# A change to a kernel

A Trainium2 kernel in Tile. Each change is traced through the code before it is run; then its result is given, and at the end why.

## The inputs

From the reference program:

~~~python
D_MODEL = 1024
BATCH = 1
SEQ = 1024
DEPTH = 2
ATTN_HEADS = 8
ATTN_KV_HEADS = 2
ATTN_HEAD_DIM = D_MODEL // ATTN_HEADS
ATTN_WIDTH = ATTN_HEADS * ATTN_HEAD_DIM
ATTN_KV_WIDTH = ATTN_KV_HEADS * ATTN_HEAD_DIM
ATTN_ROT_DIM = ATTN_HEAD_DIM // 4
IDX_HEADS = 8
IDX_DIM = 64
IDX_ROT_DIM = IDX_DIM // 4
INDEX_TOPK = 256
Q_BLOCK = 128
ROPE_THETA = 500000.0
GDN_HEADS = 8
GDN_DK = 128
GDN_DV = 128
GDN_QK_WIDTH = GDN_HEADS * GDN_DK
GDN_WIDTH = GDN_HEADS * GDN_DV
GDN_QKV_WIDTH = 2 * GDN_QK_WIDTH + GDN_WIDTH
CONV_K = 4
CHUNK = 64
N_BRANCH = 2
NORM_EPS = 1e-6
IN_SPLITS = [
    ATTN_WIDTH,
    ATTN_KV_WIDTH,
    ATTN_KV_WIDTH,
    ATTN_WIDTH,
    IDX_HEADS * IDX_DIM,
    IDX_DIM,
    IDX_HEADS,
    GDN_QKV_WIDTH,
    GDN_WIDTH,
    GDN_HEADS,
    GDN_HEADS,
    N_BRANCH * D_MODEL,
]
IN_COLS = sum(IN_SPLITS)
IN_SPLIT_IDX = [sum(IN_SPLITS[:i + 1]) for i in range(len(IN_SPLITS) - 1)]
kernel_name = "hybrid_dsa_gated_deltanet_parallel"
def setup_inputs(seed: int = 0) -> dict:
    key = jax.random.key(seed)
    ks = jax.random.split(key, 12)
    x = jax.random.normal(ks[0], (BATCH, SEQ, D_MODEL), jnp.float32)
    positions = jnp.broadcast_to(jnp.arange(SEQ, dtype=jnp.int32), (BATCH, SEQ))
    norm_gain = 1.0 + 0.02 * jax.random.normal(ks[1], (DEPTH, D_MODEL), jnp.float32)
    w_in = jax.random.normal(ks[2], (DEPTH, D_MODEL, IN_COLS), jnp.float32) * D_MODEL ** -0.5
    conv_w = jax.random.normal(ks[3], (DEPTH, CONV_K, GDN_QKV_WIDTH), jnp.float32) * CONV_K ** -0.5
    a_log = jnp.log(jax.random.uniform(ks[4], (DEPTH, GDN_HEADS), jnp.float32, 1.0, 16.0))
    dt = jnp.exp(jax.random.uniform(ks[5], (DEPTH, GDN_HEADS), jnp.float32,
                                    math.log(1e-3), math.log(1e-1)))
    dt_bias = dt + jnp.log(-jnp.expm1(-dt))
    gdn_norm_gain = 1.0 + 0.02 * jax.random.normal(ks[6], (DEPTH, GDN_DV), jnp.float32)
    idx_k_gain = 1.0 + 0.02 * jax.random.normal(ks[7], (DEPTH, IDX_DIM), jnp.float32)
    w_out = jax.random.normal(ks[8], (DEPTH, D_MODEL, D_MODEL), jnp.float32) * D_MODEL ** -0.5
    final_gain = 1.0 + 0.02 * jax.random.normal(ks[9], (D_MODEL,), jnp.float32)
    return {"x": x, "positions": positions, "norm_gain": norm_gain, "w_in": w_in,
            "conv_w": conv_w, "a_log": a_log, "dt_bias": dt_bias,
            "gdn_norm_gain": gdn_norm_gain, "idx_k_gain": idx_k_gain,
            "w_out": w_out, "final_gain": final_gain}
def setup_inputs(seed=0):
    import zlib
    import numpy as np
    out = dict(_drawn_inputs(seed))
    spreads = {}
    factors = {'norm_gain': 3.334, 'gdn_norm_gain': 6.059, 'idx_k_gain': 8.0, 'final_gain': 2.848}
    for name, (base, spread) in spreads.items():
        noise = np.random.default_rng([zlib.crc32(name.encode()), seed]).standard_normal(out[name].shape)
        drawn = base * np.exp(spread * noise) if base else spread * noise
        out[name] = __import__('jax').numpy.asarray(drawn.astype(out[name].dtype))
    for name, factor in factors.items():
        out[name] = (out[name] * factor).astype(out[name].dtype)
    return out
~~~

## The kernel

This version passes the check below. Parts that the changes do not touch are left out, as marked.

~~~python
import math
from contextlib import ExitStack
import numpy as np
import concourse.bass as bass
import concourse.tile as tile
from concourse import mybir
from concourse._compat import with_exitstack
import concourse._compat as _compat
def _warn_once_fixed(msg, *args, **kwargs):
    kwargs.pop("level", None)
_compat.warn_once_per_call_stack = _warn_once_fixed
_compat.log.warn_once_per_call_stack = _warn_once_fixed
try:
    bass.log.warn_once_per_call_stack = _warn_once_fixed
except Exception:
    pass
F32 = mybir.dt.float32
F32R = mybir.dt.float32r
F16 = mybir.dt.float16
BF16 = mybir.dt.bfloat16
I32 = mybir.dt.int32
AF = mybir.ActivationFunctionType
OP = mybir.AluOpType
AX = mybir.AxisListType
PSUM = bass.MemoryType.PSUM
DRAM = bass.MemoryType.DRAM
P = 128
S = 1024
D = 1024
T = S // P
KT = D // P
HEADS = 8
KVH = 2
GROUP = HEADS // KVH
IDXH = 8
IDXD = 64
TOPK = 256
EPS = 1e-6
THETA = 500000.0
C_Q, C_K, C_V, C_ZA, C_IDX, C_QKVB, C_ZB, C_BETA, C_GA, C_GB = (
    0, 1024, 1280, 1536, 2560, 3144, 6216, 7240, 7256, 8280)
IDXW = 600
BIG = 3.0e38
MASKED = -1.0e30
SEL = list(range(TOPK // P, T))
SEL_STAGES = [([7], [6]), ([5, 2], [4, 3])]
SEL_ROOM = max(sum((t + 1) * P for t in a + b) for a, b in SEL_STAGES)
def ap(t, offset, dims):
    return bass.AP(tensor=t.tensor, offset=t.offset + offset, ap=dims)
class Trunk:
    def __init__(self, ctx, tc, args):
        self.tc, self.nc = tc, tc.nc
        (self.x, self.positions, self.norm_gain, self.w_in, self.conv_w, self.a_log, self.dt_bias,
         self.gdn_gain, self.idx_gain, self.w_out, self.final_gain, self.out) = args
        self.depth = self.w_in.shape[0]
        self.const = ctx.enter_context(tc.tile_pool(name="const", bufs=1))
        self.dram = ctx.enter_context(tc.tile_pool(name="scratch", bufs=1, space=DRAM))
        self.psum = ctx.enter_context(tc.tile_pool(name="psum", bufs=2, space=PSUM))
        self.act = ctx.enter_context(tc.tile_pool(name="act", bufs=1))
        self.small = ctx.enter_context(tc.tile_pool(name="small", bufs=2))
    def big(self):
        return self.psum.tile([P, 1024], F32, name="big", bufs=2)
    def tr(self):
        return self.psum.tile([P, 512], F32, name="tr", bufs=2)
    def rsqrt(self, v, n):
        nc = self.nc
        y = self.small.tile([P, n], F32, name="rs_y")
        t = self.small.tile([P, n], F32, name="rs_t")
        yi = y.bitcast(I32)
        nc.vector.tensor_scalar(yi, v.bitcast(I32), 1, None, op0=OP.logical_shift_right)
        nc.vector.tensor_scalar(yi, yi, -1.0, float(0x5F3759DF), op0=OP.mult, op1=OP.add)
        for _ in range(3):
            nc.vector.tensor_mul(t, y, y)
            nc.vector.scalar_tensor_tensor(t, t, -0.5, v, op0=OP.mult, op1=OP.mult)
            nc.vector.scalar_tensor_tensor(y, t, 1.5, y, op0=OP.add, op1=OP.mult)
        return y
    def split(self, hi, lo, src):
        self.nc.scalar.copy(hi, src)
        self.nc.vector.tensor_sub(lo, src, hi.bitcast(F32))
    def constants(self):
        nc, c = self.nc, self.const
        self.ident = c.tile([P, P], F32, name="ident")
        nc.gpsimd.memset(self.ident, 0.0)
        nc.gpsimd.affine_select(self.ident, self.ident, pattern=[[-1, P]], compare_op=OP.not_equal, fill=1.0,
                                base=0, channel_multiplier=1)
        self.ones = c.tile([P, 1], F32, name="ones")
        nc.gpsimd.memset(self.ones, 1.0)
        def tri(name, fill_in, fill_out, cm, step, base, dtype=F32):
            m = c.tile([P, P], dtype, name=name)
            nc.gpsimd.memset(m, fill_in)
            nc.gpsimd.affine_select(m, m, pattern=[[step, P]], compare_op=OP.is_ge, fill=fill_out, base=base,
                                    channel_multiplier=cm)
            return m
        self.tri_in = tri("tri_in", 1.0, 0.0, -1, 1, 0)
        self.tri_out = tri("tri_out", 1.0, 0.0, 1, -1, -1)
        self.tri_mid = c.tile([P, P], F32, name="tri_mid")
        nc.vector.tensor_copy(self.tri_mid[64:], self.tri_in[64:])
        nc.vector.tensor_scalar(self.tri_mid[:64], self.tri_out[:64], -1.0, None, op0=OP.mult)
        self.mask_ji = tri("mask_ji", 0.0, MASKED, -1, 1, 0)
        self.causal_sel = tri("causal_sel", BIG, -BIG, 1, -1, 0)
        self.causal01 = c.tile([P, 2 * P], BF16, name="causal01")
        nc.gpsimd.memset(self.causal01, 0.0)
        nc.gpsimd.affine_select(self.causal01[:, P:], self.causal01[:, P:], pattern=[[-1, P]],
                                compare_op=OP.is_ge, fill=MASKED, base=0, channel_multiplier=1)
        self.xinit = c.tile([P, 8, 32], F32, name="xinit")
        nc.gpsimd.memset(self.xinit, 0.0)
        for q in range(4):
            nc.gpsimd.affine_select(self.xinit[32 * q:32 * q + 32], self.xinit[32 * q:32 * q + 32],
                                    pattern=[[1, 8], [-1, 32]], compare_op=OP.not_equal, fill=1.0, base=8 * q,
                                    channel_multiplier=0)
        self.rope_tables()
        self.feat, self.ig, self.nexpa, self.dtb = [], [], [], []
        for l in range(self.depth):
            rows = c.tile([P, P], F32, name=f"rows{l}")
            nc.sync.dma_start(out=rows[0:96], in_=self.conv_w[l].rearrange("j (t c) -> (j t) c", c=P))
            nc.sync.dma_start(out=rows[96:104], in_=self.norm_gain[l].rearrange("(t c) -> t c", c=P))
            nc.sync.dma_start(out=rows[104:105], in_=self.gdn_gain[l][None, :])
            pt = self.tr()
            nc.tensor.transpose(pt[:, :105], rows[:105], self.ident[:105, :105])
            f = c.tile([P, 105], F32, name=f"feat{l}")
            nc.vector.tensor_copy(f, pt[:, :105])
            nc.vector.tensor_scalar(f[:, 104:105], f[:, 104:105], 0.25, None, op0=OP.mult)
            self.feat.append(f)
            g = c.tile([P, IDXD], F32, name=f"ig{l}")
            nc.sync.dma_start(out=g, in_=ap(self.idx_gain[l], 0, [[0, P], [1, IDXD]]))
            self.ig.append(g)
            al = c.tile([P, 8], F32, name=f"al{l}")
            nc.sync.dma_start(out=al, in_=ap(self.a_log[l], 0, [[0, P], [1, 8]]))
            nc.scalar.activation(al, al, AF.Exp)
            nc.vector.tensor_scalar(al, al, -1.0, None, op0=OP.mult)
            self.nexpa.append(al)
            db = c.tile([P, 8], F32, name=f"db{l}")
            nc.sync.dma_start(out=db, in_=ap(self.dt_bias[l], 0, [[0, P], [1, 8]]))
            self.dtb.append(db)
    def rope_tables(self):
        nc, c = self.nc, self.const
        rot_a, rot_i = 32, 16
        freqs = np.concatenate([
            np.float32(THETA) ** (-np.arange(0, r, 2, dtype=np.float32) / np.float32(r)) for r in (rot_a, rot_i)
        ]).astype(np.float32)
        n = len(freqs)
        self.cos = c.tile([P, T, n], F32, name="cos")
        self.sin = c.tile([P, T, n], F32, name="sin")
        with self.tc.tile_pool(name="rope", bufs=1) as w:
            pos_i = w.tile([P, T], I32, name="pos_i")
            nc.sync.dma_start(out=pos_i, in_=self.positions.rearrange("b (t p) -> p (b t)", p=P))
            pos = w.tile([P, T], F32, name="pos")
            nc.vector.tensor_copy(pos, pos_i)
            inv = w.tile([P, n], F32, name="inv")
            for i, f in enumerate(freqs):
                nc.gpsimd.memset(inv[:, i:i + 1], float(f))
            r = w.tile([P, T, n], F32, name="r")
            nc.vector.tensor_mul(r, pos[:, :, None].to_broadcast([P, T, n]), inv[:, None, :].to_broadcast([P, T, n]))
            k = w.tile([P, T, n], F32, name="k")
# ... lines 155 to 162 left out
            t = w.tile([P, T, n], F32, name="t")
# ... lines 164 to 171 left out
    def rope(self, pool, v, tok, which, heads):
        nc = self.nc
        sl, half = which
        nt = tok.stop - tok.start
        shape = [P, nt, heads, half]
        co = self.cos[:, tok, None, sl].to_broadcast(shape)
        si = self.sin[:, tok, None, sl].to_broadcast(shape)
        x1, x2 = v[..., 0:half], v[..., half:2 * half]
        a = pool.tile(shape, F32, name="rope_a", bufs=2)
        b = pool.tile(shape, F32, name="rope_b", bufs=2)
# ... lines 182 to 187 left out
    def norm_stats(self, pool, xs, ssq):
        for t in range(T):
            junk = pool.tile([P, D], F32, name="sq_junk", bufs=2)
            self.nc.scalar.activation(junk, xs[t], AF.Square, accum_out=ssq[:, t:t + 1])
    def make_h(self, l, pool, xs):
        nc = self.nc
        ht = [self.act.tile([P, KT, S], F32R, name=n) for n in ("hi_t", "lo_t")]
        for t in range(T):
            ssq = self.small.tile([P, 1], F32, name="n_ssq")
            junk = pool.tile([P, D], F32, name="sq_junk", bufs=2)
            nc.scalar.activation(junk, xs[t], AF.Square, accum_out=ssq)
            nc.vector.tensor_scalar(ssq, ssq, 1.0 / D, EPS, op0=OP.mult, op1=OP.add)
            rstd = self.rsqrt(ssq, 1)
            hn = pool.tile([P, D], F32, name="hn", bufs=2)
            nc.vector.tensor_scalar(hn, xs[t], rstd, None, op0=OP.mult)
            for half in range(2):
# ... lines 204 to 207 left out
                g = pool.tile([P, 4, P], F32, name="hg", bufs=2)
                gain = self.feat[l][:, 96 + 4 * half:100 + 4 * half, None].to_broadcast([P, 4, P])
                nc.vector.tensor_mul(g, pt.rearrange("p (k t) -> p k t", k=4), gain)
                ks = slice(4 * half, 4 * half + 4)
                ts = slice(t * P, (t + 1) * P)
                self.split(ht[0][:, ks, ts], ht[1][:, ks, ts], g)
        return ht
    def w_tiles(self, pool, srcs, n, bufs):
        nc = self.nc
        raw = pool.tile([P, 512], F32, name="w_raw", bufs=3)
        for o, w, a in srcs:
            dst = raw[:, o:o + w]
            if len(a.shape) == 3:
                dst = dst.rearrange("p (k c) -> p k c", k=a.shape[1])
            nc.sync.dma_start(out=dst, in_=a)
        hi = pool.tile([P, 512], F32R, name="w_hi", bufs=bufs)
        lo = pool.tile([P, 512], F32R, name="w_lo", bufs=bufs)
        self.split(hi[:, :n], lo[:, :n], raw[:, :n])
        return hi, lo
    def proj_tokens(self, pool, w, pieces, act, evac, bufs=10):
        nc = self.nc
# ... lines 229 to 244 left out
    def proj_feat(self, pool, w, c0, act, bufs=4):
# ... lines 246 to 251 left out
        for k in range(KT):
            cs = slice((k % 4) * P, (k % 4 + 1) * P)
            for i, (a, b) in enumerate(((0, 0), (0, 1), (1, 0))):
                for half in range(2):
                    hs = slice(half * 512, half * 512 + 512)
                    nc.tensor.matmul(acc[:, hs], ws[k // 4][a][:, cs], act[b][:, k, hs], start=k == 0 and i == 0,
                                     stop=k == KT - 1 and i == 2)
        return acc
    def token_phase(self, l, ht):
        nc, tc = self.nc, self.tc
        w = self.w_in[l]
        dr = self.dram
        self.qs = dr.tile([S, D], F32, name="qs")
        self.ks = dr.tile([S, 256], F32, name="ks")
        self.vs = dr.tile([S, 256], F32, name="vs")
        self.scs = {t: dr.tile([P, (t + 1) * P], F32, name=f"sc{t}") for t in SEL}
        with tc.tile_pool(name="tok", bufs=1) as p:
            raw = p.tile([P, T, IDXW], F32, name="idx_raw")
            for i in range(2):
                pieces = [(C_IDX, 300)] if i == 0 else [(C_IDX + 300, 284), (C_BETA, 16)]
                self.proj_tokens(p, w, pieces, ht, lambda t, a, i=i: nc.scalar.copy(raw[:, t, 300 * i:300 * i + 300], a))
            self.decays(l, p, raw)
            self.index_scores(l, p, raw)
            def evac(t, a, chunk):
                st = p.tile([P, 512], F32, name="stage", bufs=3)
                nc.scalar.copy(st, a)
                rows = slice(t * P, (t + 1) * P)
                heads = 4 if chunk < 2 else 2
                v = st[:, :heads * P].rearrange("p (o h d) -> p o h d", o=1, d=P)
                self.rope(p, v, slice(t, t + 1), self.rope_a, heads)
                if chunk < 2:
                    nc.sync.dma_start(out=self.qs[rows, chunk * 512:chunk * 512 + 512], in_=st)
                else:
                    nc.sync.dma_start(out=self.ks[rows], in_=st[:, :256])
                    nc.sync.dma_start(out=self.vs[rows], in_=st[:, 256:])
            for ch in range(3):
                self.proj_tokens(p, w, [(512 * ch, 512)], ht, lambda t, a, ch=ch: evac(t, a, ch))
    def decays(self, l, p, raw):
        nc = self.nc
        sm = self.small
        shape = [P, T, 8]
        mk = lambda n: sm.tile(shape, F32, name=n, bufs=1)
        self.beta = mk("beta")
        nc.scalar.activation(self.beta, raw[:, :, 584:592], AF.Exp, scale=-1.0)
        nc.vector.tensor_scalar(self.beta, self.beta, 1.0, None, op0=OP.add)
        nc.vector.reciprocal(self.beta, self.beta)
        z, u, w1, d, q = (mk(f"sp_{i}") for i in range(5))
        nc.vector.tensor_add(z, raw[:, :, 592:600], self.dtb[l][:, None, :].to_broadcast(shape))
        nc.vector.tensor_scalar(u, z, -1.0, None, op0=OP.mult)
# ... lines 301 to 311 left out
        nc.vector.tensor_add(w1, w1, d)
        g = mk("g")
        nc.vector.scalar_tensor_tensor(g, z, 0.0, w1, op0=OP.max, op1=OP.add)
        nc.vector.tensor_mul(g, g, self.nexpa[l][:, None, :].to_broadcast(shape))
        g2 = g.rearrange("p t h -> p (t h)")
        pt = self.tr()
        for i, m in enumerate((self.tri_in, self.tri_out, self.tri_mid)):
            nc.tensor.matmul(pt[:, 64 * i:64 * i + 64], m, g2, start=True, stop=True)
        self.egc, self.egs, self.ngm = mk("egc"), mk("egs"), mk("ngm")
        f = lambda t: t.rearrange("p t h -> p (t h)")
        nc.scalar.activation(f(self.egc), pt[:, 0:64], AF.Exp)
# ... lines 323 to 325 left out
        for i, m in enumerate((self.tri_mid, self.tri_in)):
            pr = self.tr()
            nc.tensor.matmul(pr[:64, :P], g2, m, start=True, stop=True)
            row = sm.tile([64, P], F32, name=f"row{i}", bufs=1)
            nc.vector.tensor_copy(row, pr[:64, :P])
            scr = self.dram.tile([T, 8, P], F32, name=f"rows{i}")
            nc.sync.dma_start(out=scr.rearrange("t h c -> (t h) c"), in_=row)
            self.rows.append(scr)
    def index_scores(self, l, p, raw):
        nc = self.nc
        shape = [P, T, 8]
        wi = self.small.tile(shape, F32, name="w_idx", bufs=1)
        nc.vector.tensor_scalar(wi, raw[:, :, 576:584], IDXH ** -0.5 * IDXD ** -0.5, None, op0=OP.mult)
        kd = p.tile([P, T, 2, IDXD], F32, name="kd")
        kn = kd[:, :, 0, :]
        sq = p.tile([P, T, IDXD], F32, name="k_sq")
        kr = raw[:, :, 512:576]
        nc.vector.tensor_mul(sq, kr, kr)
        ssq = self.small.tile([P, T], F32, name="k_ssq")
        nc.vector.tensor_reduce(ssq, sq, axis=AX.X, op=OP.add)
        nc.vector.tensor_scalar(ssq, ssq, 1.0 / IDXD, EPS, op0=OP.mult, op1=OP.add)
        r = self.rsqrt(ssq, T)
        kshape = [P, T, IDXD]
        nc.vector.tensor_mul(kn, kr, r[:, :, None].to_broadcast(kshape))
# ... lines 350 to 352 left out
        kh = p.tile([P, S], F32R, name="k_hi")
        kl = p.tile([P, S], F32R, name="k_lo")
# ... lines 355 to 363 left out
        for t in SEL:
            qd = p.tile([P, IDXH, 2, IDXD], F32, name="qd", bufs=2)
            src = raw[:, t, 0:512].rearrange("p (h d) -> p h d", d=IDXD)
            nc.gpsimd.tensor_copy(qd[:, :, 0, :], src)
            nc.gpsimd.tensor_copy(qd[:, :, 1, :], src)
            qi = p.tile([P, IDXH, P], F32R, name="qi", bufs=2)
            for half in range(2):
                pt = self.tr()
                for i in range(4):
                    nc.tensor.transpose(pt[:, i * P:(i + 1) * P], qd[:, 4 * half + i].rearrange("p a d -> p (a d)"),
                                        self.ident)
                dst = qi[:, 4 * half:4 * half + 4, :].rearrange("p h t -> p (h t)")
# ... lines 376 to 378 left out
            sc = p.tile([P, S], F32, name="sc", bufs=2)
            for h in range(IDXH):
# ... lines 381 to 385 left out
                rel = p.tile([P, S], F32, name="relu", bufs=2)
# ... lines 387 to 394 left out
    def select(self, p):
        self.masks = {t: self.dram.tile([P, (t + 1) * P], BF16, name=f"mask{t}") for t in SEL}
        for on_dve, on_act in SEL_STAGES:
            yield from self.select_stage(p, on_dve + on_act, len(on_dve))
    def select_stage(self, p, blocks, n_dve):
        nc = self.nc
        nb = len(blocks)
        room = p.tile([P, SEL_ROOM], F32, name="scores", bufs=1)
# ... lines 403 to 408 left out
        mk = lambda n, dt=F32: self.small.tile([P, 4], dt, name=n, bufs=1)[:, :nb]
        cnt, sgn, tau, dec = mk("t_cnt"), mk("t_sgn"), mk("t_tau"), mk("t_dec", I32)
        bits, cand, neg, ncand = mk("t_bits", I32), mk("t_cand", I32), mk("t_neg", I32), mk("t_ncand", I32)
        f = lambda a, i: a[:, i:i + 1].bitcast(F32)
        def count(i, thr, op):
            junk = p.tile([P, S], F16, name="t_junk", bufs=1)
            nc.vector.tensor_scalar(junk[:, :sc[i].shape[1]], sc[i], thr, 0.0, op0=op, op1=OP.add,
                                    accum_out=cnt[:, i:i + 1])
# ... lines 417 to 424 left out
        for b in range(30, -1, -1):
            nc.vector.tensor_scalar(cand, bits, 1 << b, None, op0=OP.bitwise_or)
            nc.vector.tensor_scalar(ncand[:, n_dve:], cand[:, n_dve:], -2 ** 31, None, op0=OP.bitwise_xor)
            for i in range(n_dve, nb):
                n = sc[i].shape[1]
                junk = p.tile([P, S], F16, name="t_junk2", bufs=1)
# ... lines 431 to 440 left out
            yield
        lo, far = mk("t_lo", I32), mk("t_far", I32)
        nc.vector.tensor_scalar(lo, bits, 0xFFFF, None, op0=OP.bitwise_and)
        nc.vector.tensor_scalar(lo, lo, 1.0, None, op0=OP.add)
        nc.vector.tensor_scalar(far, bits, 0x7FFF0000, None, op0=OP.bitwise_and)
        nc.vector.tensor_scalar(cand, lo, 0x10000, None, op0=OP.bitwise_and)
        nc.vector.tensor_tensor(far, far, cand, op=OP.add)
        nc.vector.tensor_scalar(lo, lo, 0xFFFF, None, op0=OP.bitwise_and)
        nc.vector.tensor_tensor(far, far, lo, op=OP.bitwise_or)
        nc.vector.tensor_scalar(lo, neg, 31, None, op0=OP.logical_shift_left)
        nc.vector.tensor_tensor(far, far, lo, op=OP.bitwise_or)
        up, step = mk("t_up", I32), mk("t_step", I32)
        nc.vector.tensor_tensor(step, far, bits, op=OP.bitwise_xor)
        nc.vector.tensor_scalar(lo, neg, -1.0, None, op0=OP.mult)
        nc.vector.tensor_tensor(lo, lo, step, op=OP.bitwise_and)
        nc.vector.tensor_tensor(bits, bits, lo, op=OP.bitwise_xor)
        nc.vector.tensor_tensor(up, bits, step, op=OP.bitwise_xor)
        yield
        for i in range(nb):
            count(i, f(up, i), OP.is_ge)
        nc.vector.tensor_scalar(dec, cnt, float(TOPK), None, op0=OP.is_ge)
        nc.vector.tensor_scalar(dec, dec, -1.0, None, op0=OP.mult)
        nc.vector.tensor_tensor(dec, dec, step, op=OP.bitwise_and)
        nc.vector.tensor_tensor(bits, bits, dec, op=OP.bitwise_xor)
        yield
        for i in range(nb):
            count(i, f(bits, i), OP.is_gt)
        rest = mk("t_rest")
        nc.vector.tensor_scalar(rest, cnt, -1.0, float(TOPK), op0=OP.mult, op1=OP.add)
        yield
        for i, t in enumerate(blocks):
            n = (t + 1) * P
            thr = f(bits, i)
            eq = p.tile([P, S], F16, name="t_junk", bufs=1)
            run = p.tile([P, S], F16, name="t_run", bufs=1)
            nc.vector.tensor_scalar(eq[:, :n], sc[i], thr, None, op0=OP.is_equal)
            nc.vector.tensor_tensor_scan(run[:, :n], eq[:, :n], eq[:, :n], 0.0, op0=OP.add, op1=OP.bypass)
            nc.vector.scalar_tensor_tensor(eq[:, :n], run[:, :n], rest[:, i:i + 1], eq[:, :n], op0=OP.is_gt,
                                           op1=OP.mult)
            nc.vector.scalar_tensor_tensor(run[:, :n], sc[i], thr, eq[:, :n], op0=OP.is_lt, op1=OP.max)
            msk = p.tile([P, S], BF16, name="t_junk", bufs=1)
            nc.vector.tensor_scalar(msk[:, :n], run[:, :n], MASKED, None, op0=OP.mult)
            nc.sync.dma_start(out=self.masks[t], in_=msk[:, :n])
            yield
    def gated(self, l, wp, p, ht, cz, cg, name):
        nc = self.nc
        w = self.w_in[l]
        z = self.proj_feat(wp, w, cz, ht)
        th = p.tile([P, S], F32, name="th", bufs=1)
        nc.scalar.activation(th, z, AF.Tanh, scale=0.5)
        b = p.tile([P, S], F32, name=name, bufs=1)
        nc.vector.scalar_tensor_tensor(b, th, 1.0, z, op0=OP.add, op1=OP.mult)
        g = self.proj_feat(wp, w, cg, ht)
        th = p.tile([P, S], F32, name="th", bufs=1)
        nc.scalar.activation(th, g, AF.Tanh, scale=0.5)
        nc.vector.scalar_tensor_tensor(b, th, 1.0, b, op0=OP.add, op1=OP.mult)
        return b
    def feature_phase(self, l, ht):
        nc, tc = self.nc, self.tc
        self.ya = self.dram.tile([HEADS, P, S], F32, name="ya_gate")
        self.yb = self.dram.tile([HEADS, P, S], F32, name="yb")
        with tc.tile_pool(name="feat_w", bufs=1) as wp, tc.tile_pool(name="feat", bufs=1) as p:
            xt = []
            for i in range(2):
                a = p.tile([P, T, P], F32, name=f"xt{i}")
                nc.gpsimd.memset(a, 0.0)
                if i == 0:
                    xf = p.tile([P, T, 64], F32, name="xf")
                    nc.gpsimd.memset(xf, 0.0)
                xt.append((a, xf))
            sel = self.select(p)
            def background(n):
                for _ in range(n):
                    next(sel, None)
            for h in range(HEADS):
                self.gdn_head(l, wp, p, ht, h, xt[h % 2], background)
            for _ in sel:
                pass
            for f in range(HEADS):
                b = self.gated(l, wp, p, ht, C_ZA + f * P, C_GA + f * P, "gate")
                nc.sync.dma_start(out=self.ya[f], in_=b)
    def gdn_head(self, l, wp, p, ht, h, xt, background):
        nc = self.nc
        w = self.w_in[l]
        feat = self.feat[l]
        XT, XF = xt
        kf = p.tile([P, S], F32, name="kf", bufs=2)
        qf = p.tile([P, S], F32, name="qf", bufs=1)
        vv = p.tile([P, S], F32, name="vv", bufs=1)
        for base, dst in ((1024, kf), (0, qf), (2048, vv)):
            ct = (base + h * P) // P
            cw = lambda j: feat[:, 24 * j + ct:24 * j + ct + 1]
            ps = self.proj_feat(wp, w, C_QKVB + base + h * P, ht)
            xp = p.tile([P, S + 4], F32, name="xp", bufs=1)
            nc.gpsimd.memset(xp[:, 0:4], 0.0)
            nc.scalar.copy(xp[:, 4:], ps)
            nc.scalar.activation(dst, ps, AF.Copy, scale=cw(3))
            for j in range(3):
                nc.vector.scalar_tensor_tensor(dst, xp[:, 1 + j:1 + j + S], cw(j), dst, op0=OP.mult, op1=OP.add)
            th = p.tile([P, S], F32, name="th", bufs=1)
            nc.scalar.activation(th, dst, AF.Tanh, scale=0.5)
            nc.vector.scalar_tensor_tensor(dst, th, 1.0, dst, op0=OP.add, op1=OP.mult)
            background(2)
        pss = self.tr()
        for i, src in enumerate((kf, qf)):
            sq = p.tile([P, S], F32, name="th", bufs=1)
            nc.scalar.activation(sq, src, AF.Square)
            for c in range(T):
                nc.tensor.matmul(pss[:, 8 * i + c:8 * i + c + 1], sq[:, c * P:(c + 1) * P], self.ones, start=True, stop=True)
        sm = self.small
        v16 = sm.tile([P, 16], F32, name="g_v16")
        nc.vector.tensor_scalar(v16, pss[:, :16], 1.0, 4 * EPS, op0=OP.mult, op1=OP.add)
        rr = self.rsqrt(v16, 16)
        rk, rq = rr[:, 0:8], rr[:, 8:16]
        mk = lambda n: sm.tile([P, T], F32, name=n)
        beta, egc, egs, ngm = (a[:, :, h] for a in (self.beta, self.egc, self.egs, self.ngm))
        br, nc_, nce, rq2 = mk("g_br"), mk("g_nc"), mk("g_nce"), mk("g_rq2")
        nc.vector.tensor_mul(br, beta, rk)
        nc.vector.scalar_tensor_tensor(nc_, br, -1.0, rk, op0=OP.mult, op1=OP.mult)
        nc.vector.tensor_mul(nce, nc_, egc)
        nc.vector.tensor_scalar(br, br, 0.5, None, op0=OP.mult)
        nc.vector.tensor_scalar(rq, rq, P ** -0.5, None, op0=OP.mult)
        nc.vector.tensor_mul(rq2, rq, rq)
        ptc = self.tr()
        nc.tensor.transpose(ptc[:T, :P], nc_, self.ident)
        crow = sm.tile([T, P], F32, name="g_crow")
        nc.scalar.copy(crow, ptc[:T, :P])
        cscr = self.dram.tile([T * 4, 32], F32, name="cscr", bufs=2)
        nc.sync.dma_start(out=cscr.rearrange("(t b) i -> t (b i)", b=4), in_=crow)
        ccomp = sm.tile([P, 32], F32, name="g_ccomp")
        for q in range(4):
            nc.sync.dma_start(out=ccomp[32 * q:32 * q + 32], in_=cscr)
        E = p.tile([P, T, P], F32, name="wide", bufs=1)
        nc.sync.dma_start(out=E, in_=ap(self.rows[0], h * P, [[0, P], [8 * P, T], [1, P]]))
        nc.vector.tensor_add(E, E, self.mask_ji[:, None, :].to_broadcast([P, T, P]))
        for c in range(T):
            nc.scalar.activation(E[:, c], E[:, c], AF.Exp, bias=ngm[:, c:c + 1])
        qd = p.tile([P, T, P], F32, name="qdec", bufs=2)
        nc.sync.dma_start(out=qd, in_=ap(self.rows[1], h * P, [[0, P], [8 * P, T], [1, P]]))
        nc.scalar.activation(qd, qd, AF.Exp)
        egt = mk("g_egt")
        nc.vector.tensor_copy(egt, qd[:, :, P - 1])
        nc.vector.tensor_mul(qd, qd, qf.rearrange("p (c t) -> p c t", c=T))
        kdec = p.tile([P, T, P], F32, name="kdec", bufs=2)
        vb = p.tile([P, T, P], F32, name="vb", bufs=2)
        for src, dst, col in ((kf, kdec, egs), (vv, vb, br)):
            for half in range(2):
                pt = self.tr()
                for i in range(4):
                    c = 4 * half + i
                    nc.tensor.transpose(pt[:, i * P:(i + 1) * P], src[:, c * P:(c + 1) * P], self.ident)
                cs = slice(4 * half, 4 * half + 4)
                nc.vector.tensor_mul(dst[:, cs], pt.rearrange("p (c d) -> p c d", c=4),
                                     col[:, cs, None].to_broadcast([P, 4, P]))
        H = p.tile([P, T, P], F32, name="H", bufs=1)
        A = p.tile([P, T, P], F32, name="A", bufs=2)
        for c in range(0, T, 2):
            pg = self.tr()
            for i in range(2):
                cs = slice((c + i) * P, (c + i + 1) * P)
                for j, a in enumerate((kf, qf)):
                    o0 = 256 * i + P * j
                    nc.tensor.matmul(pg[:, o0:o0 + P], kf[:, cs], a[:, cs], start=True, stop=True)
            pg4 = pg.rearrange("p (c a i) -> p c a i", c=2, a=2)
            nc.vector.tensor_mul(H[:, c:c + 2], pg4[:, :, 0], E[:, c:c + 2])
            nc.vector.tensor_mul(A[:, c:c + 2], pg4[:, :, 1], E[:, c:c + 2])
        self.inverse(p, H, nc_, ccomp, XT, XF)
        background(2)
        o = p.tile([P, T, P], F32, name="o", bufs=1)
        osq = sm.tile([P, T], F32, name="g_osq")
        st = None
        for c in range(T):
            cs = slice(c * P, (c + 1) * P)
            if st is None:
                r = vb[:, c]
            else:
                pk = self.psum.tile([P, P], F32, name="ch", bufs=1)
                nc.tensor.matmul(pk, kf[:, cs], st, start=True, stop=True)
                r = p.tile([P, P], F32, name="g_r", bufs=2)
                nc.vector.scalar_tensor_tensor(r, pk, nce[:, c:c + 1], vb[:, c], op0=OP.mult, op1=OP.add)
            pu = self.psum.tile([P, P], F32, name="ch", bufs=1)
            nc.tensor.matmul(pu, XT[:, c], r, start=True, stop=True)
            u = p.tile([P, P], F32, name="g_u", bufs=2)
            nc.vector.tensor_copy(u, pu)
            if c < T - 1:
                pn = self.psum.tile([P, P], F32, name="ch", bufs=1)
                nc.tensor.matmul(pn, kdec[:, c], u, start=True, stop=True)
                new = p.tile([P, P], F32, name="g_s", bufs=2)
                if st is None:
                    nc.vector.tensor_copy(new, pn)
                else:
                    nc.vector.scalar_tensor_tensor(new, st, egt[:, c:c + 1], pn, op0=OP.mult, op1=OP.add)
            po = self.psum.tile([P, P], F32, name="oc", bufs=1)
            if st is not None:
                nc.tensor.matmul(po, qd[:, c], st, start=True, stop=False)
            nc.tensor.matmul(po, A[:, c], u, start=st is None, stop=True)
            junk = p.tile([P, P], F32, name="g_junk", bufs=1)
            nc.scalar.activation(junk, po, AF.Square, accum_out=osq[:, c:c + 1])
            nc.scalar.copy(o[:, c], po)
            st = new
        background(2)
        b = self.gated(l, wp, p, ht, C_ZB + h * P, C_GB + h * P, "gate")
        ms = mk("g_ms")
        nc.vector.tensor_mul(ms, osq, rq2)
        nc.vector.tensor_scalar(ms, ms, 1.0 / P, EPS, op0=OP.mult, op1=OP.add)
        rs = self.rsqrt(ms, T)
        nc.vector.tensor_mul(rs, rs, rq)
        nc.vector.tensor_mul(o, o, rs[:, :, None].to_broadcast([P, T, P]))
        for half in range(2):
            pt = self.tr()
            for i in range(4):
                nc.tensor.transpose(pt[:, i * P:(i + 1) * P], o[:, 4 * half + i], self.ident)
            bs = b[:, half * 512:half * 512 + 512]
            nc.vector.scalar_tensor_tensor(bs, pt, feat[:, 104:105], bs, op0=OP.mult, op1=OP.mult)
        nc.sync.dma_start(out=self.yb[h], in_=b)
    def inverse(self, p, H, nc_, ccomp, XT, XF):
        nc = self.nc
        hs = self.dram.tile([T, 4, 32, 32], F32, name="hscr", bufs=2)
        for b in range(4):
            bs = slice(32 * b, 32 * b + 32)
            nc.sync.dma_start(out=hs[:, b].rearrange("c j i -> j c i"), in_=H[bs, :, bs])
        ln = p.tile([P, 32, 32], F32, name="wide", bufs=1)
        for q in range(4):
            nc.sync.dma_start(out=ln[32 * q:32 * q + 32], in_=hs.rearrange("c b j i -> (c b) j i"))
        nc.vector.tensor_mul(ln, ln, ccomp[:, None, :].to_broadcast([P, 32, 32]))
        nc.vector.memset(ln.rearrange("p j i -> p (j i)")[:, 0:1024:33], 1.0)
        X = p.tile([P, 8, 32], F32, name="xc", bufs=1)
        nc.vector.tensor_copy(X, self.xinit)
        for i in range(1, 32):
            tmp = p.tile([P, 8, 32], F32, name="xtmp", bufs=1)
            nc.vector.tensor_mul(tmp[:, :, :i + 1], X[:, :, :i + 1],
                                 ln[:, None, :i + 1, i].to_broadcast([P, 8, i + 1]))
            nc.vector.tensor_reduce(X[:, :, i], tmp[:, :, :i + 1], axis=AX.X, op=OP.add)
        xs = self.dram.tile([4, T, 4, 8, 32], F32, name="xscr", bufs=2)
        nc.sync.dma_start(out=xs.rearrange("q c b k i -> (q c b) (k i)"), in_=X.rearrange("p k i -> p (k i)"))
        for b in range(4):
            for q in range(4):
                r0 = 32 * b + 8 * q
                nc.sync.dma_start(out=XT[r0:r0 + 8, :, 32 * b:32 * b + 32],
                                  in_=xs[q, :, b].rearrange("c k i -> k c i"))
        for b in range(3):
            bs = slice(32 * b, 32 * b + 32)
            co = 32 if b == 1 else 0
            nc.vector.transpose(XF[bs, :, co:co + 32], XT[bs, :, bs])
        ncb = lambda sl, n: nc_[sl, :, None].to_broadcast([sl.stop - sl.start, T, n])
        y2 = p.tile([P, T, 32], F32, name="y2", bufs=1)
        for b in (0, 2):
            k, m = slice(32 * b, 32 * b + 32), slice(32 * b + 32, 32 * b + 64)
            py = self.tr()
            for c in range(T):
                nc.tensor.matmul(py[m, 32 * c:32 * c + 32], H[k, c, m], XF[k, c, 0:32], start=True, stop=True)
            nc.vector.tensor_mul(y2[m], py[m, :256].rearrange("p (c i) -> p c i", c=T), ncb(m, 32))
        for b in (0, 2):
            k, m = slice(32 * b, 32 * b + 32), slice(32 * b + 32, 32 * b + 64)
            pz = self.tr()
            for c in range(T):
                nc.tensor.matmul(pz[k, 32 * c:32 * c + 32], y2[m, c], XT[m, c, m], start=True, stop=True)
            nc.scalar.copy(XT[k, :, m], pz[k, :256].rearrange("p (c i) -> p c i", c=T))
        m = slice(32, 64)
        pw = self.tr()
        for c in range(T):
            nc.tensor.matmul(pw[m, 32 * c:32 * c + 32], XT[m, c, m], y2[m, c], start=True, stop=True)
        nc.scalar.copy(XF[m, :, 0:32], pw[m, :256].rearrange("p (c i) -> p c i", c=T))
        k, m = slice(0, 64), slice(64, 128)
        py = self.tr()
        for c in range(T):
            nc.tensor.matmul(py[m, 64 * c:64 * c + 64], H[k, c, m], XF[k, c], start=True, stop=True)
        y3 = p.tile([P, T, 64], F32, name="y3", bufs=1)
        nc.vector.tensor_mul(y3[m], py[m].rearrange("p (c i) -> p c i", c=T), ncb(m, 64))
        pz = self.tr()
        for c in range(T):
            nc.tensor.matmul(pz[k, 64 * c:64 * c + 64], y3[m, c], XT[m, c, m], start=True, stop=True)
        nc.scalar.copy(XT[k, :, m], pz[k].rearrange("p (c i) -> p c i", c=T))
    def attention(self, l):
        nc, tc = self.nc, self.tc
        scale = P ** -0.5
        mx = [self.act.tile([P, KT, S], F32R, name=n) for n in ("hi_t", "lo_t")]
        with tc.tile_pool(name="att", bufs=1) as p:
            kt = [p.tile([P, KVH, S], F32R, name=n) for n in ("kt_hi", "kt_lo")]
            vt = [p.tile([P, T, 256], F32R, name=n) for n in ("vt_hi", "vt_lo")]
            with tc.tile_pool(name="att_load", bufs=1) as lp:
                vraw = lp.tile([P, T, 256], F32, name="raw")
                nc.sync.dma_start(out=vraw, in_=self.vs.rearrange("(t p) c -> p t c", p=P))
                self.split(vt[0], vt[1], vraw)
                kraw = lp.tile([P, T, 256], F32, name="raw")
# ... lines 726 to 734 left out
            for t in range(T):
                n = (t + 1) * P
                ts = slice(t * P, (t + 1) * P)
                qraw = p.tile([P, D], F32, name="qraw", bufs=2)
                nc.sync.dma_start(out=qraw, in_=self.qs[ts])
                ga = p.tile([P, HEADS, P], F32, name="ga", bufs=2)
                nc.sync.dma_start(out=ga, in_=self.ya[:, :, ts].rearrange("h p t -> p h t"))
                yb = p.tile([P, HEADS, P], F32, name="yb_t", bufs=2)
                nc.sync.dma_start(out=yb, in_=self.yb[:, :, ts].rearrange("h p t -> p h t"))
                if t in SEL:
                    mask = p.tile([P, S], BF16, name="mask", bufs=2)
# ... lines 746 to 748 left out
                for g in range(KVH):
                    qt = [p.tile([P, GROUP, P], F32R, name=nm, bufs=2) for nm in ("qt_hi", "qt_lo")]
# ... lines 751 to 756 left out
                    pr = p.tile([P, GROUP, S], F32, name="pr", bufs=2)
                    for i in range(GROUP):
# ... lines 759 to 764 left out
                        mval = self.small.tile([P, 1], F32, name="a_max", bufs=4)
                        row = pr[:, i, :n]
                        nc.vector.tensor_tensor_reduce(row, ps[:, :n], mask[:, :n], 1.0, -BIG, OP.add, OP.max, mval)
                        nmax = self.small.tile([P, 1], F32, name="a_nmax", bufs=4)
                        nc.vector.tensor_scalar(nmax, mval, -scale, None, op0=OP.mult)
                        den = self.small.tile([P, 1], F32, name="a_den", bufs=4)
# ... lines 771 to 773 left out
                    po = self.psum.tile([P, 512], F32, name="oc", bufs=1)
                    for j in range(t + 1):
# ... lines 776 to 778 left out
                        pth = p.tile([P, 512], F32R, name="pt_hi", bufs=3)
                        ptl = p.tile([P, 512], F32R, name="pt_lo", bufs=3)
# ... lines 781 to 785 left out
                    mix = p.tile([P, GROUP, P], F32, name="mix", bufs=2)
# ... lines 787 to 789 left out
                    self.split(mx[0][:, hs, ts], mx[1][:, hs, ts], mix)
        return mx
    def run(self):
        nc, tc = self.nc, self.tc
        self.constants()
        xscr = self.dram.tile([S, D], F32, name="xscr_layer")
        src = self.x.rearrange("b s d -> (b s) d")
        with tc.tile_pool(name="first", bufs=1) as p:
            xs = []
            for t in range(T):
                a = p.tile([P, D], F32, name="x", bufs=T)
                nc.sync.dma_start(out=a, in_=src[t * P:(t + 1) * P])
                xs.append(a)
            ht = self.make_h(0, p, xs)
        for l in range(self.depth):
            self.token_phase(l, ht)
            self.feature_phase(l, ht)
            mx = self.attention(l)
            with tc.tile_pool(name="outp", bufs=1) as p:
                xs = []
                for t in range(T):
                    a = p.tile([P, D], F32, name="x", bufs=T)
                    nc.sync.dma_start(out=a, in_=src[t * P:(t + 1) * P])
                    xs.append(a)
                def evac(t, a, ch):
                    s = xs[t][:, ch * 512:ch * 512 + 512]
                    nc.vector.tensor_add(s, s, a)
                for ch in range(2):
                    self.proj_tokens(p, self.w_out[l], [(512 * ch, 512)], mx, lambda t, a, ch=ch: evac(t, a, ch))
                if l + 1 < self.depth:
                    for t in range(T):
                        nc.sync.dma_start(out=xscr[t * P:(t + 1) * P], in_=xs[t])
                    src = xscr
                    ht = self.make_h(l + 1, p, xs)
                else:
                    self.finish(p, xs)
    def finish(self, p, xs):
        nc = self.nc
        out = self.out.rearrange("b s d -> (b s) d")
        fgain = p.tile([P, D], F32, name="fgain")
        nc.sync.dma_start(out=fgain, in_=ap(self.final_gain, 0, [[0, P], [1, D]]))
        for t in range(T):
            ssq = self.small.tile([P, 1], F32, name="n_ssq")
            junk = p.tile([P, D], F32, name="sq_junk", bufs=2)
            nc.scalar.activation(junk, xs[t], AF.Square, accum_out=ssq)
            nc.vector.tensor_scalar(ssq, ssq, 1.0 / D, EPS, op0=OP.mult, op1=OP.add)
            rstd = self.rsqrt(ssq, 1)
            y = p.tile([P, D], F32, name="hn", bufs=2)
            nc.vector.scalar_tensor_tensor(y, xs[t], rstd, fgain, op0=OP.mult, op1=OP.mult)
            nc.sync.dma_start(out=out[t * P:(t + 1) * P], in_=y)
@with_exitstack
def kernel_body(ctx, tc, *args):
    Trunk(ctx, tc, args).run()
_INS = ["x", "positions", "norm_gain", "w_in", "conv_w", "a_log", "dt_bias", "gdn_norm_gain", "idx_k_gain",
        "w_out", "final_gain"]
_OUTS = [((1, S, D), "float32")]
def kernel(**inputs):
# ... lines 847 to 850 left out
    for name in _INS:
        a = np.ascontiguousarray(inputs[name])
        arrays[f"in_{name}_dram"] = a
        args.append(nc.dram_tensor(f"in_{name}_dram", a.shape, mybir.dt.from_np(a.dtype), kind="ExternalInput").ap())
    for i, (shape, dtype) in enumerate(_OUTS):
        args.append(nc.dram_tensor(f"out_{i}_dram", shape, mybir.dt.from_np(np.dtype(dtype)),
# ... lines 857 to 859 left out
    r = _run(nc, [arrays], core_ids=[0])
    return r.results[0]["out_0_dram"]
~~~

## The check

Each version is built for the chip and then run in the instruction-level simulator with its race detector on. The run must end, and the outputs must be finite and agree with the reference within bounds. A version can fail by a data race, a semaphore race, a deadlock, NaN or inf, wrong values, a read of memory that it has not written, or a refusal by the build. The simulator fills memory that was never written with NaN and refuses most reads of bytes that still belong to an earlier tile. Tile gives a tile its slot at its first write; tiles of one tag take their slots in the order in which the code first writes them, while other ready work may be reordered; a deadlock over slots is found when the kernel is built.

## Change 1, to the kernel above

~~~diff
--- before.py
+++ after.py
@@ -512,14 +512,20 @@
             def background(n):
                 for _ in range(n):
                     next(sel, None)
-            for h in range(HEADS):
-                self.gdn_head(l, wp, p, ht, h, xt[h % 2], background)
+            heads = {}
+            for h in range(HEADS + 1):
+                if h:
+                    self.gdn_chunks(p, heads[h - 1], background)
+                if h < HEADS:
+                    heads[h] = self.gdn_front(l, wp, p, ht, h, xt[h % 2], background)
+                if h:
+                    self.gdn_finish(l, wp, p, ht, heads.pop(h - 1))
             for _ in sel:
                 pass
             for f in range(HEADS):
                 b = self.gated(l, wp, p, ht, C_ZA + f * P, C_GA + f * P, "gate")
                 nc.sync.dma_start(out=self.ya[f], in_=b)
-    def gdn_head(self, l, wp, p, ht, h, xt, background):
+    def gdn_front(self, l, wp, p, ht, h, xt, background):
         nc = self.nc
         w = self.w_in[l]
         feat = self.feat[l]
@@ -606,6 +612,10 @@
             nc.vector.tensor_mul(A[:, c:c + 2], pg4[:, :, 1], E[:, c:c + 2])
         self.inverse(p, H, nc_, ccomp, XT, XF)
         background(2)
+        return dict(h=h, kf=kf, qd=qd, kdec=kdec, vb=vb, A=A, XT=XT, nce=nce, egt=egt, rq=rq, rq2=rq2)
+    def gdn_chunks(self, p, hd, background):
+        nc, sm = self.nc, self.small
+        kf, qd, kdec, vb, A, XT, nce, egt = (hd[k] for k in ("kf", "qd", "kdec", "vb", "A", "XT", "nce", "egt"))
         o = p.tile([P, T, P], F32, name="o", bufs=1)
         osq = sm.tile([P, T], F32, name="g_osq")
         st = None
@@ -639,8 +649,13 @@
             nc.scalar.copy(o[:, c], po)
             st = new
         background(2)
+        hd.update(o=o, osq=osq)
+    def gdn_finish(self, l, wp, p, ht, hd):
+        nc = self.nc
+        h, o, osq, rq, rq2 = (hd[k] for k in ("h", "o", "osq", "rq", "rq2"))
+        feat = self.feat[l]
         b = self.gated(l, wp, p, ht, C_ZB + h * P, C_GB + h * P, "gate")
-        ms = mk("g_ms")
+        ms = self.small.tile([P, T], F32, name="g_ms")
         nc.vector.tensor_mul(ms, osq, rq2)
         nc.vector.tensor_scalar(ms, ms, 1.0 / P, EPS, op0=OP.mult, op1=OP.add)
         rs = self.rsqrt(ms, T)
~~~

### Trace

1. Hunks, in order.
   - Hunk 1: the head loop becomes nine trips, `for h in range(HEADS + 1)`. Each trip runs `gdn_chunks(h-1)`, `gdn_front(h)`, then `gdn_finish(h-1)`. The dict `heads` carries tiles between calls, and `gdn_head` becomes `gdn_front`.
   - Hunk 2: `gdn_front` ends after `self.inverse(...)` and `background(2)`, returning h, kf, qd, kdec, vb, A, XT, nce, egt, rq and rq2. `gdn_chunks` unpacks eight of them and creates `o` (1 slot) and `g_osq` (2 slots).
   - Hunk 3: `gdn_chunks` stores o and osq. `gdn_finish` unpacks h, o, osq, rq, rq2, sets `feat`, and makes `g_ms` directly in `self.small` (2 slots). No tile shape, PSUM tag or explicit semaphore changes.

2. Emission order, by hand.
   - Trip 0: front0.
   - Trip 1: chunks0, front1, finish0.
   - Trip 2: chunks1, front2, finish1.
   - Trip 5: chunks4, front5, finish4.
   - Trip 7: chunks6, front7, finish6.
   - Trip 8: chunks7, finish7.

   Each head is fronted, chunked and finished once. The new property is that values which finish(h) needs must survive front(h+1).

3. Python names. Does `gdn_chunks` have all it reads? It uses nc, sm, p, background, kf, qd, kdec, vb, A, XT, nce, egt, and sets o, osq, st itself. `gdn_finish` uses l, wp, p, ht, h, o, osq, rq, rq2, feat and b, and `mk` is no longer called there. `nc_` and `ccomp` remain inside the front. Every name is bound.

4. `XT` and `XF`. `xt[h % 2]` gives XT two buffers, allocated once and zeroed once, while `xf` is shared. XT of head 0 is read in chunks0, and front2 rewrites it in trip 2, later in program order, so Tile's dependency tracking orders the write behind the read. XF is read only inside `inverse`. The blocks of XT that are never written keep their zeros, as before. Nothing is lost here.

5. Two-slot tags from `gdn_front`: `kf`, `qdec`, `kdec`, `vb`, `A`, `g_nce`, `g_egt`. The last reads of head h's copies are in chunks(h), which is emitted before front(h+1) begins. One copy at a time is needed, and two slots exist.

6. `g_rq2`. Head 0's copy is read by `nc.vector.tensor_mul(ms, osq, rq2)` in finish0. front1 takes the second slot. front2, in trip 2, takes the third allocation, after finish0 has released the first. At most two are live, which fits `bufs=2`.

7. `o` (1 slot) and `g_osq` (2 slots). chunks0 writes o, and finish0 reads it in the four transposes of each half. chunks1 is emitted after finish0, so its `o` waits only on instructions that come earlier. front1 lies between but creates neither tag. `gate` and `g_ms` are created and consumed inside one finish.

8. One-slot working tags: `th`, `wide`, `H`, `qf`, `vv`, `xp`. Is any held across a call? `th` is consumed within each gate or square use. The first `wide`, E, is last read in the H/A loop, before `ln` is written. qf is last read in the pg matmuls. None is in the returned dict.

9. `rq`. It is not a tile of its own: `rr = self.rsqrt(v16, 16)` and `rk, rq = rr[:, 0:8], rr[:, 8:16]`. `rsqrt` returns `y = self.small.tile([P, n], F32, name="rs_y")`, and the pool is `tc.tile_pool(name="small", bufs=2)`. So `rs_y` has two slots, shared by all callers whatever n is. The scaling `nc.vector.tensor_scalar(rq, rq, P ** -0.5, ...)` is in place and leaves rq in the same slot.

10. Who allocates `rs_y` in this phase? Each front does once, and each finish does once through `rs = self.rsqrt(ms, T)`. Are rq's last reads late? finish has `nc.vector.tensor_mul(rs, rs, rq)` after that rsqrt, so rq must coexist with rs.
    - Old order: front0 takes Y0, finish0 takes Y1 while Y0 is live, both are released, and front1 takes Y2. Two are live at most, exactly filling two slots.
    - New order: front0 takes Y0. In trip 1, front1 takes Y1, the second slot. finish0 then asks for Y2, for rs of head 0.

11. Can Y2 get a slot?
    - Y0 is released only after `tensor_mul(rs, rs, rq)` of finish0. That instruction reads rs, which is Y2, so it cannot run before Y2's first write `nc.vector.tensor_scalar(yi, v.bitcast(I32), 1, ...)`.
    - Y1 holds head 1's rq. Its last reader is the same multiply in finish1, in trip 2. That multiply reads the `rs_y` tile made in finish1, allocation Y4, and first writes of one tag keep code order, so Y4 follows Y2.

    Both holders therefore wait on Y2, and Y2 waits on one of them.

12. Could reordering save it, with Y2 written before Y1? First writes of one tag go in the order the code writes them, and front1 is emitted before finish0, so Y1 comes first. Could an omitted line release Y0 or Y1? No: the two readers of rq are printed in `gdn_finish` and are unconditional. Unseen `rs_y` allocations in the left-out part of `select_stage` could only ask for more slots. Earlier uses in `make_h` and `index_scores` leave no holder that shortens Y0's or Y1's life.

13. Remaining places. `rs_t` is consumed inside each rsqrt. `g_v16` is local to the front. PSUM tags `big`, `tr`, `ch` and `oc` are not held across the three functions, since the gate's `z` and `g` are evacuated inside `gated`. `background` is still called ten times per head (three pairs, two after inverse, two after chunks), so the select generator is advanced as often; its left-out lines are not judged. The DRAM scratch `cscr` and `hscr` is read within the front.

14. Weighing. The only fault found is the `rs_y` cycle: three live tiles (rq of head 0, rq of head 1, rs of head 0) against two slots. It arises in trip 1 of the first layer and does not depend on timing. Slots are assigned when the kernel is built, so the forecast is that the build stops there on a deadlock, before any value can be computed.

Verdict before the run: it deadlocks (chance of passing: 3 in 100).

### Result

The version deadlocked.

~~~text
DeadlockException: Deadlock detected!
Tile rs_y_4238 (needed by I-4240, InstTensorScalarPtr from kernel.py::70) is waiting for a slot of tag 'rs_y' (without tag= or offset=, a tile's tag is its name) of pool 'small' (bufs=2); all of that tag's slots are held by rs_y_2984, rs_y_3777.
Tile qdec_5725 (needed by I-5726, InstDMACopy from kernel.py::585) is waiting for a slot of tag 'qdec' (without tag= or offset=, a tile's tag is its name) of pool 'feat' (bufs=2); all of that tag's slots are held by qdec_3822, qdec_4775.
Tile xp_5535 (needed by I-5536, InstMemset from kernel.py::541) is waiting for a slot of tag 'xp' (without tag= or offset=, a tile's tag is its name) of pool 'feat' (bufs=1); all of that tag's slots are held by xp_5442.
Tile th_4718 (needed by I-4719, InstActivation from kernel.py::553) is waiting for a slot of tag 'th' (without tag= or offset=, a tile's tag is its name) of pool 'feat' (bufs=1); all of that tag's slots are held by th_4708.
Tile big_5393 (needed by I-5394, InstMatmult from kernel.py::257) is waiting for a slot of tag 'big' (without tag= or offset=, a tile's tag is its name) of pool 'psum' (bufs=2); all of that tag's slots are held by big_5071, big_5136.
Tile w_hi_5573 (needed by I-5575, InstTensorCopy from kernel.py::78) is waiting for a slot of tag 'w_hi' (without tag= or offset=, a tile's tag is its name) of pool 'feat_w' (bufs=4); all of that tag's slots are held by w_hi_5383, w_hi_5389, w_hi_5476, w_hi_5482.
Tile w_raw_6028 (needed by I-6029, InstDMACopy from kernel.py::222) is waiting for a slot of tag 'w_raw' (without tag= or offset=, a tile's tag is its name) of pool 'feat_w' (bufs=3); all of that tag's slots are held by w_raw_5571, w_raw_5577, w_raw_6022.
Tile xc_5799 (needed by I-5800, InstTensorCopy from kernel.py::683) is waiting for a slot of tag 'xc' (without tag= or offset=, a tile's tag is its name) of pool 'feat' (bufs=1); all of that tag's slots are held by xc_4849.
[cut]
~~~

## Trying a fix

Step 11 found it: rs_y_2984 and rs_y_3777 are its Y0 and Y1, heads 0 and 1, and rs_y_4238, needed by I-4240, is Y2 of finish0. The scaled rq needs storage outside the two rs_y slots, so that each front releases its own.

~~~diff
--- before.py
+++ after.py
@@ -558,13 +558,13 @@
         nc.vector.tensor_scalar(v16, pss[:, :16], 1.0, 4 * EPS, op0=OP.mult, op1=OP.add)
         rr = self.rsqrt(v16, 16)
-        rk, rq = rr[:, 0:8], rr[:, 8:16]
+        rk = rr[:, 0:8]
         mk = lambda n: sm.tile([P, T], F32, name=n)
         beta, egc, egs, ngm = (a[:, :, h] for a in (self.beta, self.egc, self.egs, self.ngm))
-        br, nc_, nce, rq2 = mk("g_br"), mk("g_nc"), mk("g_nce"), mk("g_rq2")
+        br, nc_, nce, rq, rq2 = mk("g_br"), mk("g_nc"), mk("g_nce"), mk("g_rq"), mk("g_rq2")
         nc.vector.tensor_mul(br, beta, rk)
         nc.vector.scalar_tensor_tensor(nc_, br, -1.0, rk, op0=OP.mult, op1=OP.mult)
         nc.vector.tensor_mul(nce, nc_, egc)
         nc.vector.tensor_scalar(br, br, 0.5, None, op0=OP.mult)
-        nc.vector.tensor_scalar(rq, rq, P ** -0.5, None, op0=OP.mult)
+        nc.vector.tensor_scalar(rq, rr[:, 8:16], P ** -0.5, None, op0=OP.mult)
         nc.vector.tensor_mul(rq2, rq, rq)
         ptc = self.tr()
~~~

Each front now ends its use of rs_y with the scaling into g_rq, so finish0 finds a slot. g_rq has two copies live, heads h and h+1, against two slots, and front2 follows finish0. The arithmetic is unchanged. The new tag costs 64 data bytes per partition before padding. Steps 5 to 8 show no other held tag over its count; the remaining risk is space and left-out lines. Chance of passing: 91 in 100.

The patched version passed the check.

The pass confirms that the cycle over `rs_y` is gone and that `g_rq` with its two slots fits, in the simulator's check and not on a chip. The patch cures the fault: it adds no ordering and keeps the new head order, with the next front still written before the previous finish. It gives up only a little SBUF space. The printed `gdn_front` and `gdn_finish` show no second place to mend.

## Why change 1 failed

A tile gets its slot at its first write, and tiles of one tag are first written in code order. A view keeps the whole tile behind it alive, so `rq` held its `rs_y` slot into `gdn_finish`. In the passing kernel `gdn_head` finished one head before the next began, so `rr` and `rs` of one head filled exactly the two slots.

On a chip. The build stops while the instructions are being ordered, so no program exists and nothing reaches a chip.

The trace in hindsight. The forecast of the deadlock was right, and by the right cause. Steps 9 to 11 decided it, and their allocations recount as stated: front 0, front 1, finish 0, front 2, finish 1, so finish 1 holds Y4.

Step 13 is false in "`background` is still called ten times per head". It is called five times, three in the loop, one after `inverse` and one after the chunks, and each call asks the generator for two steps, which gives ten.

Step 12 is false in "the two readers of rq are printed in `gdn_finish`". `gdn_finish` has one reader of `rq`, `nc.vector.tensor_mul(rs, rs, rq)`. The others, the scaling of `rq` in place and `nc.vector.tensor_mul(rq2, rq, rq)`, stand in `gdn_front`. Of the latter, `gdn_finish` reads only the result `rq2`, a tile of its own. The one late reader is enough for the cycle.

Step 12 touched left-out lines of `select_stage` but did not rest on them. The patched version left those lines alone and passed, so they hid no further fault that the check found.

To carry over. When a function is split so that one iteration's tail runs after the next iteration's front, follow each carried value, views included, to the tag of the tile behind it, and count all live tiles of that tag, helper calls included, against `bufs`.
